# A change to a kernel

A Trainium2 kernel in Tile for eight cores. Each change is traced through the code before it is run; then its result is given, and at the end why.

## The inputs

From the reference program:

~~~python
D_MODEL = 2048
BATCH = 1
SEQ = 512
DEPTH = 1
CHUNK = 64
N_BRANCH = 3
EPS = 1e-6
HG_DK = 128
HG_DV = 128
HG_WIDTH = D_MODEL // 2
HG_HEADS = HG_WIDTH // HG_DK
HG_VWIDTH = HG_HEADS * HG_DV
S5_WIDTH = D_MODEL // 2
S5_GROUP = 16
S5_GROUPS = S5_WIDTH // S5_GROUP
S5_STATE = 64
FOX_DH = 128
FOX_WIDTH = D_MODEL // 2
FOX_HEADS = FOX_WIDTH // FOX_DH
Q_BLOCK = 128
IN_SIZES = (HG_WIDTH, HG_WIDTH, HG_VWIDTH, HG_VWIDTH,
            S5_WIDTH, S5_WIDTH,
            FOX_WIDTH, FOX_WIDTH, FOX_WIDTH, FOX_HEADS, FOX_WIDTH,
            N_BRANCH * D_MODEL)
IN_WIDTH = sum(IN_SIZES)
kernel_name = 'hybrid_hgrn2_s5_fox_gated_merge'
_drawn_inputs = setup_float32
def setup_float32(seed: int = 0) -> dict:
    key = jax.random.key(0)
    ks = jax.random.split(key, 24)
    f32 = jnp.float32
    nrm = lambda k, shape, s: jax.random.normal(k, shape, f32) * s
    n_idx = jnp.arange(S5_STATE, dtype=f32)
    return {
        'x': nrm(ks[0], (BATCH, SEQ, D_MODEL), 1.0),
        'norm_g': 1.0 + nrm(ks[1], (DEPTH, D_MODEL), 0.02),
        'w_in': nrm(ks[2], (DEPTH, D_MODEL, IN_WIDTH), D_MODEL ** -0.5),
        'b_gate': nrm(ks[3], (DEPTH, N_BRANCH * D_MODEL), 0.02),
        'fox_bf': jax.random.uniform(ks[4], (DEPTH, FOX_HEADS), f32, 1.0, 4.0),
        'hg_lb': nrm(ks[5], (DEPTH, HG_WIDTH), 0.1),
        'hg_norm_g': 1.0 + nrm(ks[6], (DEPTH, HG_VWIDTH), 0.02),
        's5_a_re': -0.5 + nrm(ks[7], (DEPTH, S5_GROUPS, S5_STATE), 0.01),
        's5_a_im': math.pi * n_idx + nrm(ks[8], (DEPTH, S5_GROUPS, S5_STATE), 0.01),
        's5_log_dt': jax.random.uniform(ks[9], (DEPTH, S5_GROUPS), f32, math.log(1e-3), math.log(1e-1)),
        's5_b_re': nrm(ks[10], (DEPTH, S5_GROUPS, S5_STATE, S5_GROUP), (2 * S5_GROUP) ** -0.5),
        's5_b_im': nrm(ks[11], (DEPTH, S5_GROUPS, S5_STATE, S5_GROUP), (2 * S5_GROUP) ** -0.5),
        's5_c_re': nrm(ks[12], (DEPTH, S5_GROUPS, S5_GROUP, S5_STATE), (2 * S5_STATE) ** -0.5),
        's5_c_im': nrm(ks[13], (DEPTH, S5_GROUPS, S5_GROUP, S5_STATE), (2 * S5_STATE) ** -0.5),
        's5_d': nrm(ks[14], (DEPTH, S5_WIDTH), 1.0),
        's5_w_glu': nrm(ks[15], (DEPTH, S5_WIDTH, 2 * S5_WIDTH), S5_WIDTH ** -0.5),
        'w_br_a': nrm(ks[16], (DEPTH, HG_VWIDTH, D_MODEL), HG_VWIDTH ** -0.5),
        'w_br_b': nrm(ks[17], (DEPTH, S5_WIDTH, D_MODEL), S5_WIDTH ** -0.5),
        'w_br_c': nrm(ks[18], (DEPTH, FOX_WIDTH, D_MODEL), FOX_WIDTH ** -0.5),
        'w_out': nrm(ks[19], (DEPTH, D_MODEL, D_MODEL), D_MODEL ** -0.5),
        'final_g': 1.0 + nrm(ks[20], (D_MODEL,), 0.02),
    }
def setup_float32(seed=0):
    import zlib
    import numpy as np
    out = dict(_drawn_inputs(seed))
    spreads = {}
    factors = {'norm_g': 3.586,
     'b_gate': 8.0,
     'hg_norm_g': 24.294,
     's5_a_re': 64.0,
     's5_a_im': 64.0,
     's5_log_dt': 64.0,
     's5_b_re': 64.0,
     's5_b_im': 64.0,
     's5_c_re': 64.0,
     's5_c_im': 64.0,
     'final_g': 8.252}
    for name, (base, spread) in spreads.items():
        noise = np.random.default_rng([zlib.crc32(name.encode()), seed]).standard_normal(out[name].shape)
        drawn = base * np.exp(spread * noise) if base else spread * noise
        out[name] = __import__('jax').numpy.asarray(drawn.astype(out[name].dtype))
    for name, factor in factors.items():
        out[name] = (out[name] * factor).astype(out[name].dtype)
    return out
def setup_inputs():
    return {k: jnp.asarray(v).astype(jnp.bfloat16) for k, v in setup_float32(0).items()}
~~~

## The kernel

This version passes the check below. Parts that the changes do not touch are left out, as marked.

~~~python
import math
import ml_dtypes
import numpy as np
import concourse.tile as tile
from concourse import bass, mybir
from concourse.libnrt import PhysicalAddress
from concourse.replica_groups import get_dma_mask_from_physical, logical_to_physical_core_id
BF = mybir.dt.bfloat16
F32 = mybir.dt.float32
I32 = mybir.dt.int32
ACT = mybir.ActivationFunctionType
OP = mybir.AluOpType
AX = mybir.AxisListType
D = 2048
T = 512
KC = 16
L = 4
NCH = T // L
NK = L + 1 + NCH
EPS = 1e-6
OFF = dict(hq=0, hf=1024, hi=2048, hgate=3072, su=4096, sgate=5120, fq=6144, fk=7168, fv=8192, ff=9216,
           fgate=9224, mg=10248)
GROUP = [list(range(8))]
MAGIC = 12582912.0
LEVELS = (256, 128, 64, 32, 16, 8, 4, 2, 1)
def input_shard_spec():
    ax = ("core_a", "core_b", "hbm")
    return {
        "x": (None, None, ax),
        "norm_g": (None, ax),
        "hg_norm_g": (None, ax),
        "fox_bf": (None, ax),
        "s5_a_re": (None, ax, None),
        "s5_a_im": (None, ax, None),
        "s5_log_dt": (None, ax),
        "s5_b_re": (None, ax, None, None),
        "s5_b_im": (None, ax, None, None),
# ... lines 38 to 45 left out
def _constants():
    p = np.arange(128)
    ident = np.eye(128)
    negtri = (p[:, None] <= p[None, :]).astype(np.float64)
    maskneg = np.where(p[None, :] > p[:, None], -1e30, 0.0)
    lm = np.zeros((128, 6, 32))
    sl = p % 32
    tl = np.arange(32)
    for n, b in enumerate((16, 8, 4, 2, 1)):
        same = (sl[:, None] // (2 * b)) == (tl[None, :] // (2 * b))
        lm[:, n] = same & ((sl[:, None] // b) % 2 == 0) & ((tl[None, :] // b) % 2 == 1)
    lm[:, 5] = sl[:, None] == tl[None, :]
    bmask = (p[:, None] // 32) == np.arange(4)[None, :]
    kk = np.broadcast_to(np.concatenate([np.arange(L + 1), L * np.arange(NCH)])[None, :], (128, NK))
    glm = np.stack([((p // 16) % 2) == 0, ((p // 16) % 2) == 1], 1)
    return np.concatenate([ident, negtri, maskneg, lm.reshape(128, 192), bmask, kk, glm], 1).astype(ml_dtypes.bfloat16)
def kernel(tc, ins, outs):
    nc = tc.nc
    V, S, G, PE = nc.vector, nc.scalar, nc.gpsimd, nc.tensor
    out = outs[0]
    x = ins["x"][0]
    w_in = ins["w_in"][0].rearrange("(k p) n -> p k n", p=128)
    consts = _constants()
    ctab = nc.inline_tensor(consts, name="ctab")
    with tc.tile_pool(name="sb", bufs=1) as sb, tc.tile_pool(name="wk", bufs=2) as wk, \
            tc.tile_pool(name="ps", bufs=1, space=bass.MemoryType.PSUM) as pp:
        def acc(shape=(128, 512), dt=F32):
            return pp.tile(list(shape), dt, name="acc", tag="acc", bufs=4)
        def mix(shape=(128, 512), dt=F32):
            return pp.tile(list(shape), dt, name="mix", tag="mix", bufs=4)
        def t(shape, dt=F32, name=None, tag=None):
            return sb.tile(list(shape), dt, name=name, tag=tag or name)
        xs = t((128, 4, 256), BF, "xs")
        nc.sync.dma_start(out=xs[:], in_=x.rearrange("(a p) d -> p a d", p=128))
        cst = t((128, consts.shape[1]), BF, "cst")
        S.dma_start(out=cst[:, 0:128], in_=ctab[:, 0:128])
        identb = cst[:, 0:128]
        mneg = cst[:, 256:384]
        lmask = cst[:, 384:576].rearrange("p (l t) -> p l t", l=6)
        bmask = cst[:, 576:580]
        kk_c = cst[:, 580:580 + NK]
        glm = cst[:, 580 + NK:582 + NK]
        rown = t((2, 128), BF, "rown")
        S.dma_start(out=rown[:], in_=ins["norm_g"].rearrange("o (k p) -> (o k) p", p=128))
        S.dma_start(out=cst[:, 128:], in_=ctab[:, 128:])
        rows = t((8, 128), BF, "rows")
        G.dma_start(out=rows[0:4, :], in_=ins["s5_a_re"].rearrange("o (i g) p -> (o i) (g p)", g=2))
        G.dma_start(out=rows[4:8, :], in_=ins["s5_a_im"].rearrange("o (i g) p -> (o i) (g p)", g=2))
        ldt4 = t((4, 2), BF, "ldt4")
        G.dma_start(out=ldt4[:], in_=ins["s5_log_dt"].rearrange("o (i g) -> (o i) g", g=2))
        rowm = t((2, 128), BF, "rowm")
        bB = t((128, 2, 4, 16), BF, "bB")
        cM = t((128, 2, 64), BF, "cM")
        cN = t((128, 2, 2, 64), BF, "cN")
        for r, nm in enumerate(("re", "im")):
            G.dma_start(out=cM[:, r, :], in_=ins["s5_c_" + nm].rearrange("o g c p -> (o g c) p"))
        foxb = t((128, 1), BF, "foxb")
        pid = nc.sync.partition_id()
        Wt = {}
        def wload(name, seg, width, extra=0, into=None, ks=slice(0, KC)):
            w = into if into is not None else t((128, KC, width), BF, "W" + name)[:]
            off = OFF[seg] + extra
            nc.sync.dma_start(out=w[:, ks, :], in_=w_in[:, ks, bass.ds(pid * width + off, width)])
            Wt[name] = w
        W1 = t((128, KC, 128), BF, "W1", "slS")
        M0 = t((128, KC, 256), BF, "M0", "slC")
        for j in range(2):
            wload("mg0", "mg", 256, into=M0[:], ks=slice(8 * j, 8 * j + 8, 2))
        ntri = t((128, 512), BF, "ntri")
        V.memset(ntri[:], 1.0)
        onesb = t((128, 128), BF, "onesb")
        V.memset(onesb[:], 1.0)
        ones = t((128, 1), F32, "ones")
        V.memset(ones[:], 1.0)
# ... lines 120 to 134 left out
        V.memset(S32[:], 0.0)
        warm = mix()
        def warmup(n):
            for _ in range(n):
                PE.matmul(warm[:], lhsT=onesb[:], rhs=ntri[:], start=True, stop=True)
        def rsqrt(dst, src, scale):
            S.activation(dst, src, ACT.Abs_reciprocal_sqrt, scale=scale, bias=epsc[:, 0:1])
        xT = t((128, 2, 8, 520), BF, "xT")
        xm = t((128, 2, 520), BF, "xm")
        pcn = t((128, 2), F32, "pcn")
        ssq = t((128, 4), F32, "ssq")
        first = [acc() for _ in range(3)]
        firstw = [W1[:], M0[:, :, 0:128], M0[:, :, 128:256]]
        def xk(k):
            return xT[:, k % 2, k // 2, 0:512]
        def xpiece(kh, th):
            lo, hi = 256 * th, 256 * th + 256 + (8 if (kh, th) == (1, 1) else 0)
            ev = xT[:, kh, :, lo:hi]
            with tc.collective(replica_groups=GROUP, shared_outs=[ev], sems=1, stream="x%d%d" % (kh, th)) as cc:
                (recv,) = cc.sems
                inc = cc.remote_dma_broadcast_einops(ev, xm[:, kh, lo:hi], remote_sem=recv, repeat="R p f -> S p R f")
                cc.wait_inc(recv, inc, acquire=[ev])
        def fproj(kh, th, ns):
            cs = slice(256 * th, 256 * th + 256)
            for n in ns:
                for r in range(8):
                    PE.matmul(first[n][:, cs], lhsT=firstw[n][:, 2 * r + kh, :], rhs=xT[:, kh, r, cs],
                              start=(kh == 0 and th == 0 and r == 0), stop=(kh == 1 and r == 7), skip_group_check=True)
        with tc.manual_schedule(engines={mybir.EngineType.PE, mybir.EngineType.Activation, mybir.EngineType.DVE}):
            warmup(7)
            pTn = mix((128, 2), BF)
            PE.transpose(pTn[:], rown[:], identb[0:2, 0:2])
            V.tensor_copy(out=pcn[:], in_=pTn[:])
            for kh in range(2):
                p = mix((128, 512), BF)
                for a in range(4):
                    PE.transpose(p[:, 128 * a:128 * a + 128], xs[:, a, 128 * kh:128 * kh + 128], identb)
                for th in range(2):
                    cs = slice(256 * th, 256 * th + 256)
                    V.tensor_scalar(xm[:, kh, cs], p[:, cs], pcn[:, kh:kh + 1], None, op0=OP.mult)
                    if (kh, th) == (0, 0):
                        V.tensor_copy(out=M0[:, 1:2, 0:1], in_=xm[:, 0:1, 0:1])
                        for j in range(2):
                            wload("mg0", "mg", 256, into=M0[:], ks=slice(8 * j + 1, 8 * j + 8, 2))
            for a in range(4):
                junk = wk.tile([128, 256], BF, name="junk", tag="junk", bufs=1)
                S.activation(junk[:], xs[:, a, :], ACT.Square, accum_out=ssq[:, a:a + 1])
            S.dma_start(out=rowm[0:1, :], in_=ins["s5_d"][:, :])
            S.dma_start(out=rowm[1:2, :], in_=ins["hg_norm_g"][:, :])
            S.dma_start(out=foxb[:], in_=ins["fox_bf"][:, :].to_broadcast([128, 1]))
            V.tensor_copy(out=xm[:, 1, 512:516], in_=ssq[:])
            V.tensor_tensor(xm[:, 1, 516:520], ssq[:], xm[:, 1, 512:516], op=OP.subtract)
            for kh in range(2):
                for th in range(2):
                    xpiece(kh, th)
            pT = mix((128, 8), BF)
            PE.transpose(pT[:], rows[:], identb[0:8, 0:8])
            pc = t((128, 8), F32, "pc")
            V.tensor_copy(out=pc[:], in_=pT[:])
            ar, ai = pc[:, 0:4], pc[:, 4:8]
            warmup(3)
            ldr = t((4, 2, 64), BF, "ldr")
            V.tensor_copy(out=ldr[:], in_=ldt4[:].unsqueeze(2).to_broadcast([4, 2, 64]))
            pT2 = mix((128, 4), BF)
            PE.transpose(pT2[:], ldr[:].rearrange("a g p -> a (g p)"), identb[0:4, 0:4])
            dt_ = t((128, 4), F32, "dt")
            ldc = t((128, 4), F32, "ldc")
            V.tensor_copy(out=ldc[:], in_=pT2[:])
            S.activation(dt_[:], ldc[:], ACT.Exp)
            sm = t((128, 12, 4), F32, "sm")
            thn, tmp, tmp2, den = [sm[:, i, :] for i in range(4)]
            V.scalar_tensor_tensor(thn, ai, 1.0 / (2.0 * math.pi), dt_[:], op0=OP.mult, op1=OP.mult)
            V.tensor_tensor(tmp, ar, dt_[:], op=OP.mult)
            V.tensor_scalar(tmp2, thn, MAGIC, -MAGIC, op0=OP.add, op1=OP.add)
            V.tensor_tensor(thn, thn, tmp2, op=OP.subtract)
            mk = t((128, 4, L + 1), F32, "mk")
            V.tensor_tensor(mk[:], tmp.unsqueeze(2).to_broadcast([128, 4, L + 1]),
                            kk_c[:, 0:L + 1].unsqueeze(1).to_broadcast([128, 4, L + 1]), op=OP.mult)
            S.activation(mk[:], mk[:], ACT.Exp)
            V.tensor_copy(out=W1[:, 0:1, 0:1], in_=xm[:, 0:1, 0:1])
            for j in range(4):
                wload("su", "su", 128, into=W1[:], ks=slice(4 * j, 4 * j + 4))
            for r, nm in enumerate(("re", "im")):
                nc.sync.dma_start(out=bB[:, r], in_=ins["s5_b_" + nm].rearrange("o (i g) p c -> (o g p) i c", g=2))
            W2 = t((128, 2, KC, 128), BF, "W2", "slH")
            for j in range(2):
                wload("hf", "hf", 128, into=W2[:, 0], ks=slice(8 * j, 8 * j + 8))
            wload("hq", "hq", 128, into=W2[:, 1])
            rowb = t((6, 128), BF, "rowb")
            for b in range(3):
                nc.sync.dma_start(out=rowb[2 * b:2 * b + 2, :], in_=ins["b_gate"][0, bass.ds(
                    pid * 256 + 2048 * b, 256)].rearrange("(k p) -> k p", p=128))
            wv = t((128, KC, 257), BF, "Wv", "slD")
            nc.sync.dma_start(out=wv[:, :, 0:128], in_=w_in[:, :, bass.ds(pid * 128 + OFF["hi"], 128)])
            nc.sync.dma_start(out=wv[:, :, 128:256], in_=w_in[:, :, bass.ds(pid * 128 + OFF["fv"], 128)])
            with nc.allow_non_contiguous_dma(reason="one forget-gate column"):
                nc.sync.dma_start(out=wv[:, :, 256:257], in_=w_in[:, :, bass.ds(pid + OFF["ff"], 1)])
            slB = t((128, 2, KC, 128), BF, "slB1", "slB")
            wload("fk", "fk", 128, into=slB[:, 0])
            wload("fq", "fq", 128, into=slB[:, 1])
            wload("hgate", "hgate", 128)
            wload("sgate", "sgate", 128)
            wload("fgate", "fgate", 128)
            mg12 = t((128, 2, KC, 256), BF, "mg12", "xn")
            wload("mg1", "mg", 256, 2048, into=mg12[:, 0])
            wload("mg2", "mg", 256, 4096, into=mg12[:, 1])
            wab = t((128, 2, 8, 256), BF, "wab", "slC")
            wbr = [wab[:, 0], wab[:, 1], t((128, 8, 256), BF, "wbrc", "slS")[:]]
            for nm, w in zip("abc", wbr):
                nc.sync.dma_start(out=w, in_=ins["w_br_" + nm][0].rearrange("(k p) n -> p k n", p=128))
            wout = t((128, KC, 256), BF, "wout", "slD")
            nc.sync.dma_start(out=wout[:], in_=ins["w_out"][0].rearrange("(k p) n -> p k n", p=128))
            wglu = t((128, 8, 2, 128), BF, "wglu", "slH")
            gl_v = ins["s5_w_glu"][0].rearrange("(k p) n -> p k n", p=128)
            for h in range(2):
                nc.sync.dma_start(out=wglu[:, :, h, :], in_=gl_v[:, :, bass.ds(pid * 128 + 1024 * h, 128)])
            fg = t((128, 256), BF, "fg")
            nc.sync.dma_start(out=fg[:], in_=ins["final_g"][bass.ds(pid * 256, 256)].partition_broadcast(128))
            ang = t((128, 4, NK), F32, "ang", "AB")
            angr = t((128, 4, NK), F32, "angr", "VY")
            V.tensor_tensor(ang[:], thn.unsqueeze(2).to_broadcast([128, 4, NK]),
                            kk_c.unsqueeze(1).to_broadcast([128, 4, NK]), op=OP.mult)
            V.tensor_scalar(angr[:], ang[:], MAGIC, -MAGIC, op0=OP.add, op1=OP.add)
            V.tensor_tensor(ang[:], ang[:], angr[:], op=OP.subtract)
            CS = t((128, 2, 4, NK), F32, "CS")
            cosT, sinT = CS[:, 0, :, L + 1:], CS[:, 1, :, L + 1:]
            warmup(4)
            sq2 = sm[:, 4:6, :]
            aa = pc[:].rearrange("p (r i) -> p r i", r=2)
            V.tensor_tensor(sq2, aa, aa, op=OP.mult)
            V.tensor_tensor(den, sq2[:, 0], sq2[:, 1], op=OP.add)
            V.reciprocal(den, den)
            fproj(0, 0, (1, 2))
            glmf = t((128, 2), F32, "glmf")
            V.tensor_copy(out=glmf[:], in_=glm)
            CT = t((128, 3, 128), F32, "CT")
            for r in range(2):
                for gl in range(2):
                    V.tensor_scalar(cN[:, r, gl, :], cM[:, r, :], glmf[:, gl:gl + 1], None, op0=OP.mult)
            S.activation(angr[:], ang[:], ACT.Abs)
            S.activation(CS[:, 1], ang[:], ACT.Sin, scale=2.0 * math.pi)
            S.activation(CS[:, 0], angr[:], ACT.Sin, scale=-2.0 * math.pi, bias=epsc[:, 1:2])
            fproj(0, 1, (1, 2))
            for r in range(2):
                p = mix((128, 128), BF)
                PE.transpose(p[:], cN[:, r].rearrange("p g q -> p (g q)"), identb)
                V.tensor_copy(out=CT[:, r, :], in_=p[:])
                if r == 0:
                    V.tensor_scalar(CT[:, 2, :], p[:], -1.0, None, op0=OP.mult)
# ... lines 284 to 286 left out
            nr = sm[:, 6:8, :]
            V.tensor_tensor(nr, pw[:, :, 1, :], c10[:], op=OP.subtract)
            za, zb, zz = sm[:, 8:10, :], sm[:, 10:12, :], t((128, 2, 4), F32, "zz")
            V.tensor_tensor(za, nr, ar.unsqueeze(1).to_broadcast([128, 2, 4]), op=OP.mult)
            V.tensor_tensor(zb, nr, ai.unsqueeze(1).to_broadcast([128, 2, 4]), op=OP.mult)
            V.tensor_tensor(zz[:, 0], za[:, 0], zb[:, 1], op=OP.add)
            V.tensor_tensor(zz[:, 1], za[:, 1], zb[:, 0], op=OP.subtract)
            V.tensor_tensor(zz[:], zz[:], den.unsqueeze(1).to_broadcast([128, 2, 4]), op=OP.mult)
            rho_t = t((128, 4, NCH), F32, "rho")
# ... lines 296 to 299 left out
            bt2 = t((128, 2, 4, 16), F32, "bt2")
            V.tensor_tensor(bt[:], bB[:], zz[:, 0].unsqueeze(1).unsqueeze(3).to_broadcast([128, 2, 4, 16]), op=OP.mult)
            V.tensor_tensor(bt2[:], bB[:], zz[:, 1].unsqueeze(1).unsqueeze(3).to_broadcast([128, 2, 4, 16]), op=OP.mult)
            for gl in range(2):
                q = slice(64 * gl, 64 * gl + 64)
                V.tensor_tensor(BBp[q, 0, :, gl, :], bt[q, 0], bt2[q, 1], op=OP.subtract)
                V.tensor_tensor(BBp[q, 1, :, gl, :], bt[q, 1], bt2[q, 0], op=OP.add)
            fproj(1, 0, (1, 2))
            fproj(1, 1, (1, 2))
            ss = t((128, 4), F32, "ss")
            V.tensor_reduce(ss[:], xT[:, 1, :, 512:520].rearrange("p r (h a) -> p a r h", h=2), axis=AX.XY, op=OP.add)
            rx = t((128, 4), F32, "rx")
            rsqrt(rx[:], ss[:], 1.0 / D)
            rxb = t((128, 2, 4), BF, "rxb")
            V.tensor_copy(out=rxb[:, 0], in_=rx[:])
            V.tensor_tensor(rxb[:, 1], rx[:], rxb[:, 0], op=OP.subtract)
            dgs = [t((128, 4, 128), BF, "dg%d" % h, ("f2", "f0")[h]) for h in range(2)]
            for h in range(2):
                V.tensor_tensor(dgs[h][:], identb.unsqueeze(1).to_broadcast([128, 4, 128]),
                                rxb[:, h].unsqueeze(2).to_broadcast([128, 4, 128]), op=OP.mult)
        def powers(E, o, nk, terms, op, bufs):
            ab = []
            for n, (src, pr) in enumerate(terms):
                a = t((128, nk, 128), F32, "pwa", bufs[n])[:]
                E.tensor_tensor(a.rearrange("p k (i c) -> p k i c", i=4),
                                src.rearrange("p (i c) -> p i c", i=4).unsqueeze(1).to_broadcast([128, nk, 4, 32]),
                                pw[:, pr, 0:nk, :].unsqueeze(3).to_broadcast([128, nk, 4, 32]), op=OP.mult)
                ab.append(a)
            E.tensor_tensor(o, ab[0], ab[1], op=op)
        pcm = t((128, 2), F32, "pcm")
        ghg = t((128, 1), F32, "ghg")
        d_col = pcm[:, 0:1]
        B_re, B_im = [BBp[:, r].rearrange("p i g c -> p (i g c)") for r in range(2)]
        C_re, C_im, C_ren = [CT[:, n, :] for n in range(3)]
        Wk = t((128, L, 2, 128), BF, "Wk")
        Gk = t((128, 2, L + 1, 128), BF, "Gk")
        powers(G, Gk[:, 1], L + 1, [(C_ren, 1), (C_im, 0)], OP.subtract, ("Ml", "yall"))
        powers(V, Wk[:, :, 0, :], L, [(B_re, 0), (B_im, 1)], OP.subtract, ("f0", "f1"))
        powers(V, Wk[:, :, 1, :], L, [(B_re, 1), (B_im, 0)], OP.add, ("f0", "f1"))
        powers(V, Gk[:, 0], L + 1, [(C_re, 0), (C_im, 1)], OP.subtract, ("AB", "VY"))
        Gri = lambda r, ks, cs: Gk[:, r, ks, cs]
        BT = t((128, L, 2, 128), BF, "BT")
        rbc = t((128, 512), F32, "rbc")
# ... lines 343 to 351 left out
        G.tensor_copy(out=fbf[:], in_=foxb[:])
# ... lines 353 to 355 left out
        def gather(src, name, tag):
            src = src[:].rearrange("p m c -> p (m c)") if len(src.shape) == 3 else src[:]
            ev = t((128, 8, src.shape[1]), BF, name, tag)
            with tc.collective(replica_groups=GROUP, shared_outs=[ev[:]], sems=1, stream=name) as cc:
                (recv,) = cc.sems
                inc = cc.remote_dma_broadcast_einops(ev[:], src, remote_sem=recv, repeat="R p f -> S p R f")
                cc.wait_inc(recv, inc, acquire=[ev[:]])
            return ev
        def scaled(dst):
            def f(p):
                V.tensor_tensor(dst, p[:], rbc[:], op=OP.mult)
            return f
        def silu2(name):
            def f(p):
                z = wk.tile([128, 512], BF, name="z", tag="zg")
                V.tensor_tensor(z[:], p[:], rbc[:], op=OP.mult)
                th = wk.tile([128, 512], BF, name="th", tag="th")
                S.activation(th[:], z[:], ACT.Tanh, scale=0.5)
                o = t((128, 512), BF, "sl" + name)
                V.scalar_tensor_tensor(o[:], th[:], 1.0, z[:], op0=OP.add, op1=OP.mult)
                sil[name] = o
            return f
        def tokens(a):
            def f(p):
                S.activation(tn[:, a, :], p[:, 0:256], ACT.Copy, scale=rx[:, a:a + 1])
                S.activation(lsg[:, a:a + 1], p[:, 256:257], ACT.Identity, scale=rx[:, a:a + 1], bias=fbf[:])
            return f
        def feature(name, post, col=0):
            p = acc()
            for k in range(KC):
                PE.matmul(p[:], lhsT=Wt[name][:, k, col:col + 128], rhs=xk(k), start=(k == 0), stop=(k == KC - 1))
                if k == KC - 1:
                    post(p)
                yield
        def token(a):
            p = acc((128, 257))
            for k in range(KC):
                PE.matmul(p[:], lhsT=xk(k)[:, 128 * a:128 * a + 128], rhs=wv[:, k, :], start=(k == 0), stop=(k == KC - 1))
                if k == KC - 1:
                    tokens(a)(p)
                yield
        glp = []
        def glu(h):
            p = acc()
            for k in range(8):
                PE.matmul(p[:], lhsT=wglu[:, k, h, :], rhs=yall[:, k, :], start=(k == 0), stop=(k == 7))
                if k == 7:
                    glp.append(p)
                yield
        def stream():
            yield from feature("hf", scaled(zf[:]))
            yield from feature("hq", scaled(hq[:]))
# ... lines 408 to 417 left out
            for m in range(2):
                yield from feature("mg2", scaled(gth[:, 2, m, :]), 128 * m)
        todo = stream()
        def fill(n):
            for _ in range(n):
                next(todo)
        def gate_tanh(b):
            for m in range(2):
                S.activation(gth[:, b, m, :], gth[:, b, m, :], ACT.Tanh, scale=0.5, bias=bgh[:, 2 * b + m:2 * b + m + 1])
        def columns():
            pTm = mix((128, 2), BF)
            PE.transpose(pTm[:], rowm[:], identb[0:2, 0:2])
            V.tensor_copy(out=pcm[:], in_=pTm[:])
            V.tensor_scalar(ghg[:], pcm[:, 1:2], 0.5, None, op0=OP.mult)
        def b_turn(ks):
            for k in ks:
                p = mix((128, 2, 128), BF)
                for r in range(2):
                    PE.transpose(p[:, r, :], Wk[:, k, r, :], identb)
                S.copy(out=BT[:, k], in_=p[:])
        def conv_kernel():
            kp = mix((128, L, 32))
            for r in range(2):
                for i in range(4):
                    PE.matmul(kp[32 * i:32 * i + 32, :, :], lhsT=Wk[:, 0, r, 32 * i:32 * i + 32],
                              rhs=Gri(r, slice(0, L), slice(32 * i, 32 * i + 32)), start=(r == 0), stop=(r == 1),
                              tile_position=(0, 32 * i))
            for i in range(4):
                S.copy(out=Kb[32 * i:32 * i + 32, :, 32 * i:32 * i + 32], in_=kp[32 * i:32 * i + 32, :, :])
            V.scalar_tensor_tensor(Kb[:, 0, :], identb, d_col, Kb[:, 0, :], op0=OP.mult, op1=OP.add)
        AB = t((128, 2, 2, 4, NCH), F32, "AB")
        def states():
            wp = [mix((128, 2, NCH)) for _ in range(4)]
            for r in range(2):
                for s in range(L):
                    for i in range(4):
                        q = slice(32 * i, 32 * i + 32)
                        PE.matmul(wp[i][:, r, :], lhsT=BT[q, L - 1 - s, r, :], rhs=uv[q, :, s], start=(s == 0),
                                  stop=(s == L - 1), tile_position=(32 * i, 0))
            for i in range(4):
                for n, tab in enumerate((cosT, sinT)):
                    V.tensor_tensor(AB[:, n, :, i, :], wp[i][:], tab[:, i, :].unsqueeze(1).to_broadcast([128, 2, NCH]), op=OP.mult)
        sm6 = t((128, 6, 4, 32), BF, "sm6")
        def small_levels(half):
            p = mix((128, 3, 4, 32))
            for l in range(3):
                lv = 3 * half + l
                for j in range(4):
                    for h in range(4):
                        o = 128 * j + 32 * h
                        a_ = Ml[:, 4 + lv, o:o + 32] if lv < 5 else hk[:, o:o + 32]
                        b_ = Ml[:, 4 + lv, o:o + 32] if lv < 5 else hq[:, o:o + 32]
                        PE.matmul(p[32 * h:32 * h + 32, l, j, :], lhsT=a_, rhs=b_, start=True, stop=True,
# ... lines 471 to 474 left out
        def score(a):
# ... lines 476 to 480 left out
            sc = wk.tile([128, 512], F32, name="fsc", tag="f2k", bufs=5)
            V.scalar_tensor_tensor(sc[:, 0:n], p[:, 0:n], 128.0 ** -0.5, negc[:, 0:n], op0=OP.mult, op1=OP.add)
            st = wk.tile([128, 4], F32, name="fst", tag="fst")
            V.tensor_reduce(st[:, 0:1], sc[:, 0:n], axis=AX.X, op=OP.max, negate=True)
            pr = wk.tile([128, 512], BF, name="fpr", tag="fpr")
# ... lines 486 to 489 left out
        def turn(a):
            pr = fpr[a]
            p2 = mix((128, 4, 128), BF)
            for j in range(a + 1):
                PE.transpose(p2[:, j, :], pr[:, 128 * j:128 * j + 128], identb)
            V.tensor_copy(out=PT[:, 0:a + 1, 128 * a:128 * a + 128], in_=p2[:, 0:a + 1, :])
        with tc.manual_schedule(engines={mybir.EngineType.PE}):
# ... lines 497 to 520 left out
            VY = t((128, 2, 2, 4, NCH), F32, "VY")
# ... lines 522 to 537 left out
            NL = len(LEVELS)
            Ml = t((128, NL, 512), BF, "Ml")
            for n, b in enumerate(LEVELS):
                view = lambda ap: ap.rearrange("p (n two b) -> p n two b", two=2, b=b)
                Dl = wk.tile([128, 512], F32, name="Dl", tag="f2k", bufs=5)
                El = wk.tile([128, 512], BF, name="El", tag="El", bufs=2)
                cv, dv, ev, mv = view(cum[:]), view(Dl[:]), view(El[:]), view(Ml[:, n, :])
                ref = cv[:, :, 0, b - 1:b].to_broadcast([128, T // (2 * b), b])
                E = G if b in (128, 32, 8) else V
                E.tensor_tensor(dv[:, :, 1, :], cv[:, :, 1, :], ref, op=OP.subtract)
                E.tensor_tensor(dv[:, :, 0, :], ref, cv[:, :, 0, :], op=OP.subtract)
                S.activation(El[:], Dl[:], ACT.Exp, scale=-1.0)
                V.tensor_tensor(mv[:, :, 1, :], view(hq[:])[:, :, 1, :], ev[:, :, 1, :], op=OP.mult)
                V.tensor_tensor(mv[:, :, 0, :], view(hk[:])[:, :, 0, :], ev[:, :, 0, :], op=OP.mult)
            fill(32)
            S.activation(lsg[:], lsg[:], ACT.Softplus, scale=-1.0)
            fill(16)
            Sc = t((128, 3, 512), BF, "Sc", "BT")
            G.memset(Sc[:, 0, 0:128], 0.0)
            yp = mix((128, 512))
            ypv = yp[:].rearrange("p (j s) -> p j s", s=L)
            for tau in range(L):
                PE.matmul(ypv[:, :, tau:L], lhsT=Kb[:, tau, :], rhs=uv[:, :, 0:L - tau], start=(tau == 0), stop=False,
                          skip_group_check=True)
            fill(4)
            for s in range(L):
                for r in range(2):
                    for i in range(4):
                        PE.matmul(ypv[32 * i:32 * i + 32, :, s], lhsT=Gri(r, s + 1, slice(32 * i, 32 * i + 32)),
                                  rhs=Xs[:, r, i, :], start=False, stop=(r == 1), tile_position=(0, 32 * i),
                                  skip_group_check=True)
            y2 = t((128, 512), BF, "y2")
            S.activation(y2[:], yp[:], ACT.Gelu_apprx_tanh)
# ... lines 571 to 573 left out
            llo = t((128, 4), BF, "llo")
            V.tensor_copy(out=lhi[:], in_=lsg[:])
            V.tensor_tensor(llo[:], lsg[:], lhi[:], op=OP.subtract)
            lb = t((128, 2, 4, 128), BF, "lb")
            V.tensor_copy(out=lb[:, 0], in_=lhi[:].unsqueeze(2).to_broadcast([128, 4, 128]))
            V.tensor_copy(out=lb[:, 1], in_=llo[:].unsqueeze(2).to_broadcast([128, 4, 128]))
            V.tensor_copy(out=ntri[:, 0:128], in_=cst[:, 128:256])
            fill(4)
            cp = mix()
            for j in range(4):
                for hl in range(2):
                    PE.matmul(cp[:, 128 * j:512], lhsT=lb[:, hl, j, :], rhs=ntri[:, 0:512 - 128 * j],
                              start=(j == 0 and hl == 0), stop=(j == 3 and hl == 1), skip_group_check=True)
            negc = t((128, 512), F32, "negc", "f2")
            S.copy(out=negc[:], in_=cp[:])
            PT = t((128, 4, 512), BF, "PT", "CS")
            fill(4)
            p = mix()
            PE.matmul(p[:, 128:256], lhsT=Ml[:, 1, 0:128], rhs=Ml[:, 1, 128:256], start=True, stop=True)
            PE.matmul(p[:, 256:512], lhsT=Ml[:, 0, 0:128], rhs=Ml[:, 0, 256:512], start=True, stop=True)
            S.copy(out=Sc[:, 0, 128:512], in_=p[:, 128:512])
            p = mix()
            PE.matmul(p[:, 256:512], lhsT=Ml[:, 0, 128:256], rhs=Ml[:, 0, 256:512], start=True, stop=True)
            PE.matmul(p[:, 0:128], lhsT=Ml[:, 1, 256:384], rhs=Ml[:, 1, 384:512], start=True, stop=True)
            S.copy(out=Sc[:, 1, 256:512], in_=p[:, 256:512])
            S.copy(out=Sc[:, 2, 384:512], in_=p[:, 0:128])
            fill(4)
            p = mix()
            for j in range(4):
                o = 128 * j
                PE.matmul(p[0:64, 64 * j:64 * j + 64], lhsT=Ml[:, 2, o:o + 64], rhs=Ml[:, 2, o + 64:o + 128],
                          start=True, stop=True, tile_position=(0, 0))
            S.copy(out=S64[0:64].rearrange("p j c -> p (j c)"), in_=p[0:64, 0:256])
            fill(2)
            p = mix()
            for j in range(4):
                for h in range(2):
                    o = 128 * j + 64 * h
                    PE.matmul(p[64 * h:64 * h + 32, 32 * j:32 * j + 32], lhsT=Ml[:, 3, o:o + 32], rhs=Ml[:, 3, o + 32:o + 64],
                              start=True, stop=True, tile_position=(0, 64 * h))
            for h in range(2):
                S.copy(out=S32[64 * h:64 * h + 32, :, h, :],
# ... lines 616 to 697 left out
        def branch(n):
            o = 128 * n
            parts = []
            for b in range(3):
# ... lines 702 to 706 left out
                g = wk.tile([128, 2, 128], F32, name="gg", tag="f2k", bufs=5)
# ... lines 708 to 714 left out
        def outproj(a):
            p = mix((128, 256))
            for r in range(8):
                for m in range(2):
                    PE.matmul(p[:], lhsT=mall[a][:, r, 128 * m:128 * m + 128], rhs=wout[:, 2 * r + m, :],
                              start=(r == 0 and m == 0), stop=(r == 7 and m == 1))
            pos.append(p)
# ... lines 722 to 727 left out
        def evac(a):
            res = wk.tile([128, 256], F32, name="res", tag="res")
            V.scalar_tensor_tensor(res[:], pos[a][:], 0.5, xs[:, a, :], op0=OP.mult, op1=OP.add)
            junk = wk.tile([128, 256], BF, name="junk", tag="junk", bufs=1)
# ... lines 732 to 734 left out
            with tc.collective(replica_groups=GROUP, shared_outs=[ev], sems=1, stream="fin%d" % a) as cc:
                (recv,) = cc.sems
                for arm in tc.SwitchCoreId([mybir.EngineType.Pool], n=128):
# ... lines 738 to 743 left out
                    if me == 0:
                        cc.wait_inc(recv, sum(m.bit_count() for m in masks), acquire=[ev])
        def norm(a, halves=(0, 1)):
            ev, o = fin[:, a], of[:, a]
            if 0 in halves:
                V.tensor_reduce(fst[:, a, 0:1], ev[:, :, 128:129].bitcast(F32), axis=AX.XY, op=OP.add)
                rsqrt(fst[:, a, 1:2], fst[:, a, 0:1], 1.0 / D)
            for h in halves:
                rs = slice(4 * h, 4 * h + 4)
                V.tensor_scalar(o[:, rs], ev[:, rs, 0:128].bitcast(BF), fst[:, a, 1:2], None, op0=OP.mult)
                nc.sync.dma_start(out=out[0, 128 * a:128 * a + 128, 1024 * h:1024 * h + 1024],
                                  in_=o[:, rs].rearrange("p r f -> p (r f)"))
# ... lines 756 to 775 left out
~~~

## The check

Each version is built for the chip and then run in the instruction-level simulator with its race detector on. The run must end, and the outputs must be finite and agree with the reference within bounds. A version can fail by a data race, a semaphore race, a deadlock, NaN or inf, wrong values, a read of memory that it has not written, or a refusal by the build. The simulator fills memory that was never written with NaN and refuses most reads of bytes that still belong to an earlier tile. Tile gives a tile its slot at its first write; tiles of one tag take their slots in the order in which the code first writes them, while other ready work may be reordered; a deadlock over slots is found when the kernel is built. The race detector takes semaphore waits and drains, with what follows from them, as order. Queue order serves between TensorE's matmuls and transposes, except in the row-tile case below; on another engine it does not order a compute instruction's write after an earlier compute instruction's read, whatever the distance. It also counts as data races, when nothing orders them, two engines on one PSUM bank and 32-partition quadrant, reads included; two matmuls from different row tiles of one tiling mode into one bank and quadrant; and two Pool instructions in which different Q7 cores both read or both write the same 16 partitions, the cores being counted from each operand's start partition. A wait on an engine's compute instruction covers its earlier compute instructions. Most reads of SBUF or PSUM bytes last written under another tensor's name are refused, padding included.

## Change 1, to the kernel above

~~~diff
--- before.py
+++ after.py
@@ -58,7 +58,7 @@
     bmask = (p[:, None] // 32) == np.arange(4)[None, :]
     kk = np.broadcast_to(np.concatenate([np.arange(L + 1), L * np.arange(NCH)])[None, :], (128, NK))
     glm = np.stack([((p // 16) % 2) == 0, ((p // 16) % 2) == 1], 1)
-    return np.concatenate([ident, negtri, maskneg, lm.reshape(128, 192), bmask, kk, glm], 1).astype(ml_dtypes.bfloat16)
+    return np.concatenate([ident, kk, glm, negtri, maskneg, lm.reshape(128, 192), bmask], 1).astype(ml_dtypes.bfloat16)
 def kernel(tc, ins, outs):
     nc = tc.nc
     V, S, G, PE = nc.vector, nc.scalar, nc.gpsimd, nc.tensor
@@ -80,23 +80,27 @@
         cst = t((128, consts.shape[1]), BF, "cst")
         S.dma_start(out=cst[:, 0:128], in_=ctab[:, 0:128])
         identb = cst[:, 0:128]
-        mneg = cst[:, 256:384]
-        lmask = cst[:, 384:576].rearrange("p (l t) -> p l t", l=6)
-        bmask = cst[:, 576:580]
-        kk_c = cst[:, 580:580 + NK]
-        glm = cst[:, 580 + NK:582 + NK]
+        kk_c = cst[:, 128:128 + NK]
+        glm = cst[:, 128 + NK:130 + NK]
+        c0 = 130 + NK
+        mtri = cst[:, c0:c0 + 128]
+        mneg = cst[:, c0 + 128:c0 + 256]
+        lmask = cst[:, c0 + 256:c0 + 448].rearrange("p (l t) -> p l t", l=6)
+        bmask = cst[:, c0 + 448:c0 + 452]
         rown = t((2, 128), BF, "rown")
         S.dma_start(out=rown[:], in_=ins["norm_g"].rearrange("o (k p) -> (o k) p", p=128))
-        S.dma_start(out=cst[:, 128:], in_=ctab[:, 128:])
+        bB = t((128, 2, 4, 16), BF, "bB")
+        for r, nm in enumerate(("re", "im")):
+            S.dma_start(out=bB[:, r], in_=ins["s5_b_" + nm].rearrange("o (i g) p c -> (o g p) i c", g=2))
         rows = t((8, 128), BF, "rows")
-        G.dma_start(out=rows[0:4, :], in_=ins["s5_a_re"].rearrange("o (i g) p -> (o i) (g p)", g=2))
-        G.dma_start(out=rows[4:8, :], in_=ins["s5_a_im"].rearrange("o (i g) p -> (o i) (g p)", g=2))
+        S.dma_start(out=rows[0:4, :], in_=ins["s5_a_re"].rearrange("o (i g) p -> (o i) (g p)", g=2))
+        S.dma_start(out=rows[4:8, :], in_=ins["s5_a_im"].rearrange("o (i g) p -> (o i) (g p)", g=2))
         ldt4 = t((4, 2), BF, "ldt4")
-        G.dma_start(out=ldt4[:], in_=ins["s5_log_dt"].rearrange("o (i g) -> (o i) g", g=2))
+        S.dma_start(out=ldt4[:], in_=ins["s5_log_dt"].rearrange("o (i g) -> (o i) g", g=2))
         rowm = t((2, 128), BF, "rowm")
-        bB = t((128, 2, 4, 16), BF, "bB")
         cM = t((128, 2, 64), BF, "cM")
         cN = t((128, 2, 2, 64), BF, "cN")
+        G.dma_start(out=cst[:, 128:c0], in_=ctab[:, 128:c0])
         for r, nm in enumerate(("re", "im")):
             G.dma_start(out=cM[:, r, :], in_=ins["s5_c_" + nm].rearrange("o g c p -> (o g c) p"))
         foxb = t((128, 1), BF, "foxb")
@@ -109,8 +113,8 @@
             Wt[name] = w
         W1 = t((128, KC, 128), BF, "W1", "slS")
         M0 = t((128, KC, 256), BF, "M0", "slC")
-        for j in range(2):
-            wload("mg0", "mg", 256, into=M0[:], ks=slice(8 * j, 8 * j + 8, 2))
+        for kh, j in ((0, 0), (0, 1), (1, 0)):
+            wload("mg0", "mg", 256, into=M0[:], ks=slice(8 * j + kh, 8 * j + 8, 2))
         ntri = t((128, 512), BF, "ntri")
         V.memset(ntri[:], 1.0)
         onesb = t((128, 128), BF, "onesb")
@@ -147,19 +151,27 @@
         firstw = [W1[:], M0[:, :, 0:128], M0[:, :, 128:256]]
         def xk(k):
             return xT[:, k % 2, k // 2, 0:512]
-        def xpiece(kh, th):
-            lo, hi = 256 * th, 256 * th + 256 + (8 if (kh, th) == (1, 1) else 0)
+        pcm = t((128, 2), F32, "pcm")
+        ghg = t((128, 1), F32, "ghg")
+        d_col = pcm[:, 0:1]
+        def columns():
+            pTm = mix((128, 2), BF)
+            PE.transpose(pTm[:], rowm[:], identb[0:2, 0:2])
+            V.tensor_copy(out=pcm[:], in_=pTm[:])
+            V.tensor_scalar(ghg[:], pcm[:, 1:2], 0.5, None, op0=OP.mult)
+        pieces = [(0, 0, 128), (0, 128, 256), (0, 256, 512), (1, 0, 256), (1, 256, 512)]
+        def xpiece(kh, lo, hi):
+            hi += 8 if (kh, hi) == (1, 512) else 0
             ev = xT[:, kh, :, lo:hi]
-            with tc.collective(replica_groups=GROUP, shared_outs=[ev], sems=1, stream="x%d%d" % (kh, th)) as cc:
+            with tc.collective(replica_groups=GROUP, shared_outs=[ev], sems=1, stream="x%d%d" % (kh, lo)) as cc:
                 (recv,) = cc.sems
                 inc = cc.remote_dma_broadcast_einops(ev, xm[:, kh, lo:hi], remote_sem=recv, repeat="R p f -> S p R f")
                 cc.wait_inc(recv, inc, acquire=[ev])
-        def fproj(kh, th, ns):
-            cs = slice(256 * th, 256 * th + 256)
-            for n in ns:
+        def fproj(kh, lo, hi):
+            for n in (1, 2):
                 for r in range(8):
-                    PE.matmul(first[n][:, cs], lhsT=firstw[n][:, 2 * r + kh, :], rhs=xT[:, kh, r, cs],
-                              start=(kh == 0 and th == 0 and r == 0), stop=(kh == 1 and r == 7), skip_group_check=True)
+                    PE.matmul(first[n][:, lo:hi], lhsT=firstw[n][:, 2 * r + kh, :], rhs=xT[:, kh, r, lo:hi],
+                              start=(kh == 0 and lo == 0 and r == 0), stop=(kh == 1 and r == 7), skip_group_check=True)
         with tc.manual_schedule(engines={mybir.EngineType.PE, mybir.EngineType.Activation, mybir.EngineType.DVE}):
             warmup(7)
             pTn = mix((128, 2), BF)
@@ -169,34 +181,35 @@
                 p = mix((128, 512), BF)
                 for a in range(4):
                     PE.transpose(p[:, 128 * a:128 * a + 128], xs[:, a, 128 * kh:128 * kh + 128], identb)
-                for th in range(2):
-                    cs = slice(256 * th, 256 * th + 256)
-                    V.tensor_scalar(xm[:, kh, cs], p[:, cs], pcn[:, kh:kh + 1], None, op0=OP.mult)
-                    if (kh, th) == (0, 0):
-                        V.tensor_copy(out=M0[:, 1:2, 0:1], in_=xm[:, 0:1, 0:1])
-                        for j in range(2):
-                            wload("mg0", "mg", 256, into=M0[:], ks=slice(8 * j + 1, 8 * j + 8, 2))
+                for k_, lo, hi in pieces:
+                    if k_ == kh:
+                        V.tensor_scalar(xm[:, kh, lo:hi], p[:, lo:hi], pcn[:, kh:kh + 1], None, op0=OP.mult)
+                        if kh == 0 and lo == 0:
+                            V.tensor_copy(out=M0[:, 9:10, 0:1], in_=xm[:, 0:1, 0:1])
+                            wload("mg0", "mg", 256, into=M0[:], ks=slice(9, 16, 2))
             for a in range(4):
                 junk = wk.tile([128, 256], BF, name="junk", tag="junk", bufs=1)
                 S.activation(junk[:], xs[:, a, :], ACT.Square, accum_out=ssq[:, a:a + 1])
             S.dma_start(out=rowm[0:1, :], in_=ins["s5_d"][:, :])
             S.dma_start(out=rowm[1:2, :], in_=ins["hg_norm_g"][:, :])
             S.dma_start(out=foxb[:], in_=ins["fox_bf"][:, :].to_broadcast([128, 1]))
-            V.tensor_copy(out=xm[:, 1, 512:516], in_=ssq[:])
-            V.tensor_tensor(xm[:, 1, 516:520], ssq[:], xm[:, 1, 512:516], op=OP.subtract)
-            for kh in range(2):
-                for th in range(2):
-                    xpiece(kh, th)
+            warmup(6)
+            fproj(*pieces[0])
             pT = mix((128, 8), BF)
             PE.transpose(pT[:], rows[:], identb[0:8, 0:8])
             pc = t((128, 8), F32, "pc")
             V.tensor_copy(out=pc[:], in_=pT[:])
             ar, ai = pc[:, 0:4], pc[:, 4:8]
-            warmup(3)
             ldr = t((4, 2, 64), BF, "ldr")
             V.tensor_copy(out=ldr[:], in_=ldt4[:].unsqueeze(2).to_broadcast([4, 2, 64]))
             pT2 = mix((128, 4), BF)
             PE.transpose(pT2[:], ldr[:].rearrange("a g p -> a (g p)"), identb[0:4, 0:4])
+            V.tensor_copy(out=xm[:, 1, 512:516], in_=ssq[:])
+            V.tensor_tensor(xm[:, 1, 516:520], ssq[:], xm[:, 1, 512:516], op=OP.subtract)
+            for piece in pieces:
+                xpiece(*piece)
+            V.tensor_copy(out=W1[:, 0:1, 0:1], in_=xm[:, 0:1, 0:1])
+            V.tensor_copy(out=cst[:, c0:c0 + 1], in_=identb[:, 0:1])
             dt_ = t((128, 4), F32, "dt")
             ldc = t((128, 4), F32, "ldc")
             V.tensor_copy(out=ldc[:], in_=pT2[:])
@@ -211,11 +224,9 @@
             V.tensor_tensor(mk[:], tmp.unsqueeze(2).to_broadcast([128, 4, L + 1]),
                             kk_c[:, 0:L + 1].unsqueeze(1).to_broadcast([128, 4, L + 1]), op=OP.mult)
             S.activation(mk[:], mk[:], ACT.Exp)
-            V.tensor_copy(out=W1[:, 0:1, 0:1], in_=xm[:, 0:1, 0:1])
             for j in range(4):
                 wload("su", "su", 128, into=W1[:], ks=slice(4 * j, 4 * j + 4))
-            for r, nm in enumerate(("re", "im")):
-                nc.sync.dma_start(out=bB[:, r], in_=ins["s5_b_" + nm].rearrange("o (i g) p c -> (o g p) i c", g=2))
+            nc.sync.dma_start(out=cst[:, c0:], in_=ctab[:, c0:])
             W2 = t((128, 2, KC, 128), BF, "W2", "slH")
             for j in range(2):
                 wload("hf", "hf", 128, into=W2[:, 0], ks=slice(8 * j, 8 * j + 8))
@@ -258,13 +269,12 @@
             V.tensor_tensor(ang[:], ang[:], angr[:], op=OP.subtract)
             CS = t((128, 2, 4, NK), F32, "CS")
             cosT, sinT = CS[:, 0, :, L + 1:], CS[:, 1, :, L + 1:]
-            warmup(4)
             sq2 = sm[:, 4:6, :]
             aa = pc[:].rearrange("p (r i) -> p r i", r=2)
             V.tensor_tensor(sq2, aa, aa, op=OP.mult)
             V.tensor_tensor(den, sq2[:, 0], sq2[:, 1], op=OP.add)
             V.reciprocal(den, den)
-            fproj(0, 0, (1, 2))
+            fproj(*pieces[1])
             glmf = t((128, 2), F32, "glmf")
             V.tensor_copy(out=glmf[:], in_=glm)
             CT = t((128, 3, 128), F32, "CT")
@@ -274,7 +284,7 @@
             S.activation(angr[:], ang[:], ACT.Abs)
             S.activation(CS[:, 1], ang[:], ACT.Sin, scale=2.0 * math.pi)
             S.activation(CS[:, 0], angr[:], ACT.Sin, scale=-2.0 * math.pi, bias=epsc[:, 1:2])
-            fproj(0, 1, (1, 2))
+            fproj(*pieces[2])
             for r in range(2):
                 p = mix((128, 128), BF)
                 PE.transpose(p[:], cN[:, r].rearrange("p g q -> p (g q)"), identb)
@@ -304,8 +314,8 @@
                 q = slice(64 * gl, 64 * gl + 64)
                 V.tensor_tensor(BBp[q, 0, :, gl, :], bt[q, 0], bt2[q, 1], op=OP.subtract)
                 V.tensor_tensor(BBp[q, 1, :, gl, :], bt[q, 1], bt2[q, 0], op=OP.add)
-            fproj(1, 0, (1, 2))
-            fproj(1, 1, (1, 2))
+            fproj(*pieces[3])
+            fproj(*pieces[4])
             ss = t((128, 4), F32, "ss")
             V.tensor_reduce(ss[:], xT[:, 1, :, 512:520].rearrange("p r (h a) -> p a r h", h=2), axis=AX.XY, op=OP.add)
             rx = t((128, 4), F32, "rx")
@@ -317,6 +327,7 @@
             for h in range(2):
                 V.tensor_tensor(dgs[h][:], identb.unsqueeze(1).to_broadcast([128, 4, 128]),
                                 rxb[:, h].unsqueeze(2).to_broadcast([128, 4, 128]), op=OP.mult)
+            V.tensor_copy(out=ntri[:, 0:128], in_=mtri)
         def powers(E, o, nk, terms, op, bufs):
             ab = []
             for n, (src, pr) in enumerate(terms):
@@ -326,9 +337,6 @@
                                 pw[:, pr, 0:nk, :].unsqueeze(3).to_broadcast([128, nk, 4, 32]), op=OP.mult)
                 ab.append(a)
             E.tensor_tensor(o, ab[0], ab[1], op=op)
-        pcm = t((128, 2), F32, "pcm")
-        ghg = t((128, 1), F32, "ghg")
-        d_col = pcm[:, 0:1]
         B_re, B_im = [BBp[:, r].rearrange("p i g c -> p (i g c)") for r in range(2)]
         C_re, C_im, C_ren = [CT[:, n, :] for n in range(3)]
         Wk = t((128, L, 2, 128), BF, "Wk")
@@ -424,11 +432,6 @@
         def gate_tanh(b):
             for m in range(2):
                 S.activation(gth[:, b, m, :], gth[:, b, m, :], ACT.Tanh, scale=0.5, bias=bgh[:, 2 * b + m:2 * b + m + 1])
-        def columns():
-            pTm = mix((128, 2), BF)
-            PE.transpose(pTm[:], rowm[:], identb[0:2, 0:2])
-            V.tensor_copy(out=pcm[:], in_=pTm[:])
-            V.tensor_scalar(ghg[:], pcm[:, 1:2], 0.5, None, op0=OP.mult)
         def b_turn(ks):
             for k in ks:
                 p = mix((128, 2, 128), BF)
@@ -577,7 +580,6 @@
             lb = t((128, 2, 4, 128), BF, "lb")
             V.tensor_copy(out=lb[:, 0], in_=lhi[:].unsqueeze(2).to_broadcast([128, 4, 128]))
             V.tensor_copy(out=lb[:, 1], in_=llo[:].unsqueeze(2).to_broadcast([128, 4, 128]))
-            V.tensor_copy(out=ntri[:, 0:128], in_=cst[:, 128:256])
             fill(4)
             cp = mix()
             for j in range(4):
~~~

### Trace

1. The diff, in order.
 - `_constants`: columns reordered to ident, kk, glm, negtri, maskneg, lm, bmask.
 - Views of `cst` moved; `mtri` is new, with c0 = 130+NK.
 - `bB`, `rows` and `ldt4` loads move to the Activation queue; `cst` is split into 0:128 (Activation), 128:c0 (Pool) and c0: (sync, later).
 - `M0` load: three slices first, and the fourth after a DVE touch of `M0[:, 9:10, 0:1]`.
 - `pcm`, `ghg`, `d_col` and `columns` move up.
 - `xpiece` and `fproj` take (kh, lo, hi); `pieces` has five entries.
 - `xm` is written by piece; the old `warmup(3)` and `warmup(4)` go and `warmup(6)` comes.
 - `fproj(*pieces[0])` is placed after `warmup(6)`; the five `xpiece` calls follow the `pT2` transpose.
 - The `W1` touch moves up and a `cst` touch at c0 is new; the later `fproj` calls take pieces 1 to 4.
 - The `ntri[:, 0:128]` copy moves to the end of the first manual schedule.

2. Constant columns. NK = 4+1+128 = 133, so c0 = 263. Old width: 128+128+128+192+4+133+2 = 715. New: 128+133+2 = 263, then negtri 263:391, maskneg 391:519, lm 519:711, bmask 711:715. The views give `mtri` 263:391, `mneg` c0+128:c0+256 = 391:519, `lmask` 519:711, `bmask` 711:715, `kk_c` 128:261 and `glm` 261:263. All agree with the concatenation.

3. Who writes each part of `cst` before its reads? `identb` comes from the first Activation DMA. `kk_c` and `glm` come from the Pool DMA `cst[:, 128:c0]`, traced before `mk`, `ang` and `glmf`. The tail comes from `nc.sync.dma_start(out=cst[:, c0:], in_=ctab[:, c0:])`, traced after the DVE touch of column 263 and before `V.tensor_copy(out=ntri[:, 0:128], in_=mtri)`. The touch writes one column, which the DMA then overwrites; Tile orders that write after write. The printed reads are covered.

4. The moved small loads. `bB`, `rows` and `ldt4` keep their shapes and source patterns; the issuing queue changes, and for `bB` also the place in the code. They are plain loads, which the Trainium skill allows from the Activation queue as from sync. Their readers (`pT`, `ldr`, `bt`) are traced later, so Tile makes each wait on the DMA's semaphore.

5. `M0` slices. Each `wload` takes k from 8j+kh to 8j+8, step 2. (0,0): 0,2,4,6. (0,1): 8,10,12,14. (1,0): 1,3,5,7. The later one: 9,11,13,15. All sixteen are loaded. The touch writes column 0 of k = 9, inside the later load, so nothing loaded is lost. `fproj` with kh = 0 reads k = 2r, hence 0 to 14 even, already traced as loaded.

6. PSUM of `first[1]` and `first[2]`. The first matmul has start with kh=0, lo=0, r=0 on columns 0:128. It clears the bits of the whole bank over four quadrants. For columns 0:128, r = 1 to 7 accumulate. For 128:256 and 256:512, r = 0 finds clear bits and overwrites, then adds. The kh=1 pieces cover 0:256 and 256:512 and add. Each `first[n]` has its own bank, and `stop` is no hazard. The accumulation is sound if its operands are.

7. Does each `fproj` call have its data? Its rhs is `xT[:, kh, r, lo:hi]`. The writer is `xpiece`: `ev = xT[:, kh, :, lo:hi]`, filled by `cc.remote_dma_broadcast_einops(ev, xm[:, kh, lo:hi], ...)` and awaited by `cc.wait_inc(recv, inc, acquire=[ev])`. In the new order the code reads:
 `warmup(6)`
 `fproj(*pieces[0])`
 then `pT`, `pc`, `ldr`, `pT2`, the two `xm[:, 1, 512:520]` writes, and only then `for piece in pieces: xpiece(*piece)`.
 For pieces[0] = (0, 0, 128) the first matmul is n = 1, r = 0 with rhs `xT[:, 0, 0, 0:128]`. At that place in the trace no instruction has written `xT`.

8. Could some earlier line have filled `xT`? It is made by `xT = t((128, 2, 8, 520), BF, "xT")`, after the left-out lines 120 to 134, so those cannot have written it under that name. Between that line and the early `fproj` all lines are printed: `xm`, `pcn`, `ssq`, `first`, the definitions, `warmup(7)`, the transposes, the scalings into `xm`, the `M0` touch and load, the squares into `ssq`, and DMAs into `rowm` and `foxb`. None writes `xT`.

9. Could Tile move the matmuls behind the collective? Dependencies follow trace order. The matmuls come first, so they have no read-after-write edge to the collective; the collective has a write-after-read edge to them instead. PE is also listed in `tc.manual_schedule(engines={...})`, which leaves PE in the written order. The acquire of `ev` belongs to the later collective and cannot cover an earlier reader. So the read precedes the writing on every schedule.

10. What does that read meet? The slot of `xT` is given at its first write, which comes after this read. Either the reader finds no backing slot, or it reads bytes that nothing has written, filled with NaN and refused. All 16 matmuls of the call read such bytes (8 values of r, two n). Were the read let through, NaN would go into `first[1]` and `first[2]`, columns 0:128, and stay there through accumulation; that would be the later symptom.

11. The other `fproj` calls. Pieces 1 to 4 are placed after the five `xpiece` calls, and each reads inside its piece: 128:256, 256:512, then 0:256 and 256:512 of kh = 1. The last collective runs to 520 and carries `ssq`, whose parts in `xm` are written before it. These are in order.

12. Remaining places. `columns` reads `rowm`, whose DMAs are traced before any printed point where it could be called; its call sites are left out. `ntri[:, 0:128]` is overwritten after the printed warmups, and the `cp` matmuls read it later. `warm` keeps its mix slot only through `warmup(6)`, a shorter life than before. The `W1` touch precedes its four loads. These places hold no fault that the printed lines show.

13. Weighing. One fault is certain on every schedule: the projection of the first token piece is issued ahead of the broadcast that fills `xT`. It is met early and comes before any output could turn NaN. A refusal by the builder, for a read of a tile without a slot, or NaN reaching the accumulators, are other faces of the same cause. The forecast is a read of memory that was never written.

Verdict before the run: it reads memory that it has not written, or goes out of bounds (chance of passing: 3 in 100).

### Result

The version read memory that it had not written, or went out of bounds.

~~~text
concourse.bass_interp.WorkerFailure: Worker process crashed during simulation: 1 (exit code 1), 2 (exit code 1), 3 (exit code 1), 4 (exit code 1), 5 (exit code 1), 6 (exit code 1), 7 (exit code 1), 8 (exit code 1)
Worker 1 raised RuntimeError: Attempt to read data for sbuf tensor xT_154 (id: 28) accessed memory that's uninitialized
(The other workers' errors are in this exception's `raised`, and on stderr.)
~~~

## Trying a fix

Step 7 found it: `xT_154` in the message is the tile `xT`, read by `fproj(*pieces[0])` ahead of the `xpiece` loop that fills it. The call must follow that loop; there its PE wait also stands behind the `pT` and `pT2` transposes.

~~~diff
--- before.py
+++ after.py
@@ -195,5 +195,4 @@
             S.dma_start(out=foxb[:], in_=ins["fox_bf"][:, :].to_broadcast([128, 1]))
             warmup(6)
-            fproj(*pieces[0])
             pT = mix((128, 8), BF)
             PE.transpose(pT[:], rows[:], identb[0:8, 0:8])
@@ -209,4 +208,5 @@
             for piece in pieces:
                 xpiece(*piece)
+            fproj(*pieces[0])
             V.tensor_copy(out=W1[:, 0:1, 0:1], in_=xm[:, 0:1, 0:1])
             V.tensor_copy(out=cst[:, c0:c0 + 1], in_=identb[:, 0:1])
~~~

All 16 matmuls of the first piece now follow the collective whose `acquire=[ev]` covers columns 0:128, and still precede the other pieces, so the start flag stays first. The broadcasts need only DVE and PE work placed before the call, so no cycle arises, and no tile is added. What remains is a fault hidden so far in left-out lines, such as an earlier use of `ntri` or of the tail of `cst`. Chance of passing: 85 in 100.

The patched version passed the check.

The run confirms that the call below the `xpiece` loop is enough; the patched version was not run on a chip. The patch cures the fault. It gives up the call's place ahead of the `pT` and `pT2` transposes; raising the two `xm` writes and the loop above `warmup(6)` is another place to mend. The forecast says "only DVE and PE work": the last broadcast also needs ACT's squares in `ssq`.

## Why change 1 failed

The deciding rule is that `wait_inc` executes nothing by default and makes later accesses to the acquired buffer wait, not earlier ones; what is later is set by the order of the code. Before the change, all four `xpiece` calls stood above the first `fproj`, which protected these reads.

A chip would be harmed too: the matmuls would take whatever SBUF held into columns 0:128 of `first[1]` and `first[2]`, and piece (1, 0, 256) would add to it (not run).

The trace in hindsight. The cause is the one forecast; steps 7 to 9 decided it.

Step 10 left open a tile without a slot against unwritten bytes; the result settles that the program was built and the simulator refused the read.

Step 12 says that the `rowm` DMAs are traced before any printed point where `columns` could be called. Its definition now stands above those DMAs, so a call between them would be possible, though no printed line makes one. Step 12 also says more than the printed lines allow about `warm`: `warm` keeps its slot "only through `warmup(6)`". Before, its last printed use was `warmup(4)`, so the shorter life holds for the printed lines, but "only" cannot be known, since lines 497 to 520 and others are left out.

Step 11, which found the other four `fproj` calls in order, agrees with the pass: the patched version leaves them as they were.

To carry over. When a change moves a read ahead of other work, check that the collective writing its operand is still traced before it: `cc.wait_inc(..., acquire=[...])` protects accesses to the acquired buffers that come later in the code, not earlier ones.
